# A change to a kernel

A Trainium2 kernel in Tile. Each change is traced through the code before it is run; then its result is given, and at the end why.

## The inputs

From the reference program:

~~~python
D_MODEL = 2048
BATCH = 1
SEQ = 512
DEPTH = 1
CHUNK = 64
N_META = 16
Q_BLOCK = 128
EPS = 1e-6
NEG_BIG = -1e30
MLA_HEADS = 8
Q_LORA = 512
KV_LORA = 512
NOPE_DIM = 128
ROPE_DIM = 64
V_DIM = 128
ROPE_THETA = 10000.0
SB_HEADS = 8
SB_HEAD_DIM = 128
A_WIDTH = MLA_HEADS * V_DIM
B_WIDTH = SB_HEADS * SB_HEAD_DIM
IN_SPLITS = (Q_LORA, KV_LORA, ROPE_DIM, B_WIDTH, B_WIDTH, B_WIDTH, D_MODEL, D_MODEL)
IN_COLS = sum(IN_SPLITS)
PEER_HEADS = 8
PEER_NKEYS = 128
PEER_N_EXPERTS = PEER_NKEYS * PEER_NKEYS
PEER_TOPK = 16
PEER_QDIM = 256
PEER_HALF = PEER_QDIM // 2
PEER_BLOCK = 128
kernel_name = "hybrid_mla_stickbreaking_peer_block"
_drawn_inputs = setup_inputs
def setup_inputs(seed: int = 0) -> dict:
    key = jax.random.key(seed)
    ks = jax.random.split(key, 20)
    f32 = jnp.float32
    def nrm(k, shape, scale):
        return jax.random.normal(k, shape, f32) * scale
    def gain(k, shape):
        return 1.0 + 0.05 * jax.random.normal(k, shape, f32)
    offsets = jax.random.randint(ks[1], (BATCH, 1), 0, 64) * CHUNK
    positions = (offsets + jnp.arange(SEQ, dtype=jnp.int32)[None, :]).astype(jnp.int32)
    return {
        "x": nrm(ks[0], (BATCH, SEQ, D_MODEL), 1.0),
        "positions": positions,
        "meta_tokens": nrm(ks[2], (N_META, D_MODEL), 1.0),
        "norm_mix_g": gain(ks[3], (DEPTH, D_MODEL)),
        "w_in": nrm(ks[4], (DEPTH, D_MODEL, IN_COLS), D_MODEL ** -0.5),
        "mla_q_norm_g": gain(ks[5], (DEPTH, Q_LORA)),
        "mla_w_uq": nrm(ks[6], (DEPTH, Q_LORA, MLA_HEADS * (NOPE_DIM + ROPE_DIM)), Q_LORA ** -0.5),
        "mla_kv_norm_g": gain(ks[7], (DEPTH, KV_LORA)),
        "mla_w_uk": nrm(ks[8], (DEPTH, KV_LORA, MLA_HEADS * NOPE_DIM), KV_LORA ** -0.5),
        "mla_w_uv": nrm(ks[9], (DEPTH, KV_LORA, MLA_HEADS * V_DIM), KV_LORA ** -0.5),
        "w_branch_a": nrm(ks[10], (DEPTH, A_WIDTH, D_MODEL), A_WIDTH ** -0.5),
        "w_branch_b": nrm(ks[11], (DEPTH, B_WIDTH, D_MODEL), B_WIDTH ** -0.5),
        "w_out": nrm(ks[12], (DEPTH, D_MODEL, D_MODEL), D_MODEL ** -0.5),
        "norm_ffn_g": gain(ks[13], (DEPTH, D_MODEL)),
        "peer_w_q": nrm(ks[14], (DEPTH, D_MODEL, PEER_HEADS * PEER_QDIM), D_MODEL ** -0.5),
        "peer_sub_keys": nrm(ks[15], (DEPTH, PEER_HEADS, 2, PEER_NKEYS, PEER_HALF), PEER_HALF ** -0.5),
        "peer_u": nrm(ks[16], (DEPTH, PEER_N_EXPERTS, D_MODEL), D_MODEL ** -0.5),
        "peer_v": nrm(ks[17], (DEPTH, PEER_N_EXPERTS, D_MODEL), 0.2),
        "final_norm_g": gain(ks[18], (D_MODEL,)),
    }
def setup_inputs(seed=0):
    import zlib
    import numpy as np
    out = dict(_drawn_inputs(seed))
    spreads = {}
    factors = {'mla_q_norm_g': 8.0, 'mla_kv_norm_g': 7.213, 'norm_ffn_g': 8.0}
    for name, (base, spread) in spreads.items():
        noise = np.random.default_rng([zlib.crc32(name.encode()), seed]).standard_normal(out[name].shape)
        drawn = base * np.exp(spread * noise) if base else spread * noise
        out[name] = __import__('jax').numpy.asarray(drawn.astype(out[name].dtype))
    for name, factor in factors.items():
        out[name] = (out[name] * factor).astype(out[name].dtype)
    return out
~~~

## The kernel

This version passes the check below. Parts that the changes do not touch are left out, as marked.

~~~python
import math
from contextlib import ExitStack
import numpy as np
import concourse.bass as bass
import concourse.tile as tile
from concourse import mybir
F32 = mybir.dt.float32
F32R = mybir.dt.float32r
BF16 = mybir.dt.bfloat16
F16 = mybir.dt.float16
I32 = mybir.dt.int32
U32 = mybir.dt.uint32
# ... lines 13 to 19 left out
P = 128
D = 2048
# ... lines 22 to 24 left out
LEN = SEQ + META
XW = 576
EPS = 1e-6
NEG = -1e30
H = 8
QL = 512
ROPE = 64
NK = 128
# ... lines 33 to 39 stand in the diff
NT = 3
GRP = 4
TB = 32
SB = 16
GW = 32768.0
# ... lines 45 to 51 stand in the diff
STEPS = [[(g, q) for q in ((0, 1), (4, 5), (2, 3))[i % DEEP] for g in range(i - DEEP + 1, i + 1) if 0 <= g < NG] +
         [(i, q) for q in STAY if i < NG] for i in range(NG + DEEP - 1)]
BLOCKS = [b for step in STEPS for b in step]
assert len(set(BLOCKS)) == len(BLOCKS) == 8 * NG
IN_SPLITS = (512, 512, 64, 1024, 1024, 1024, D, D)
OFFS = np.cumsum((0,) + IN_SPLITS)
CONST = {}
MIXER_CONST = ("tri", "perm", "neg", "qneg", "freq", "sign", "halfpi")
def _constants():
    p = np.arange(P)
    cols = {
        "ident": np.eye(P),
        "ones": np.ones((P, P)),
# ... lines 65 to 67 left out
        "qneg": np.where(p[:, None] < 64, NEG, 0.0) * np.ones((1, 64)),
        "freq": (10000.0 ** (-((p % 32) / 32.0)))[:, None],
        "sign": np.where(p % 64 < 32, -1.0, 1.0)[:, None],
        "iota": np.arange(TOPK)[None, :] * np.ones((P, 1)),
        "first": np.where(np.arange(TOPK) < 4, 16 * np.arange(TOPK), 48 + 4 * np.arange(TOPK))[None, :] * np.ones((P, 1)),
        "pad": np.zeros((P, 42)),
# ... lines 74 to 112 left out
def _order():
    todo = [(n, m) for m in range(KC) for n in ("ga", "gb")]
    out = [("kr", 0), ("sq", 0), ("sk", 0), ("sv", 0)]
    def gates(n):
        out.extend(todo.pop(0) for _ in range(n))
# ... lines 118 to 130 left out
def _layout(x, positions, meta_tokens, norm_mix_g, w_in, mla_q_norm_g, mla_w_uq, mla_kv_norm_g,
# ... lines 132 to 142 left out
    def tile_of(name, m, hf):
        c = slice(m * P, (m + 1) * P)
# ... lines 145 to 170 left out
        if name == "sub":
            s = sub.reshape(16, NK, P)[m * 8:(m + 1) * 8]
# ... lines 173 to 177 left out
    ut = u.reshape(NK, NK, 2, 8, P).transpose(0, 2, 4, 3, 1).reshape(NK * 2, P, 1024)
    vb = v.reshape(NG, GRP, P, 8, 256).transpose(0, 3, 2, 1, 4).reshape(NG, 8, P, 1024)
    vb = np.stack([vb[b] for b in BLOCKS])
# ... lines 181 to 185 left out
    return {"front": front, "ut": c(ut), "vb": c(vb), "u": c(u), "v": c(v), "xt": c(xt),
            "pos": c(pos[None]), "gains": c(gains), "const": CONST_ARR[0], "const_m": CONST_ARR[1],
            "sel": c(np.concatenate([np.arange(P)[:, None] // (P // n) == np.arange(n)[None, :] for n in PARTS],
                                    axis=1).astype(np.float32)),
            "iota": c(np.broadcast_to(np.arange(P, dtype=np.float32), (P, P)))}
def _two_pi_pieces(scale):
    out, rest = [], 2.0 * math.pi * scale
    for _ in range(4):
# ... lines 194 to 198 left out
def body(tc, nc, a, dbg=None):
    V, S, T, G, SP = nc.vector, nc.scalar, nc.tensor, nc.gpsimd, nc.sync
    top = ExitStack()
    cp = top.enter_context(tc.tile_pool(name="const", bufs=1, side="left"))
    wp = top.enter_context(tc.tile_pool(name="weights", bufs=3, side="left"))
    pp = top.enter_context(tc.tile_pool(name="psum", bufs=8, space=PSUM))
    dp = top.enter_context(tc.tile_pool(name="dram", bufs=1, space=DRAM))
    def ps_tile(name="ps"):
        return pp.tile([P, 512], F32, name=name, tag="ps")
    more = {"n": 0, "pool": None, "of": (4, (1,)), "raw": None, "raws": 0}
    def raw_half():
        if more["raw"] is not None:
            more["raws"] += 1
            if more["raws"] % 5 == 0:
                return more["raw"].tile([P, 1024], F32, name="wr", bufs=1)
        return wp.tile([P, 1024], F32, name="wr", tag="wr", bufs=4)
    def wtile(src, eng=None, parts=False):
        more["n"] += 1
        extra = more["pool"] is not None and more["n"] % more["of"][0] in more["of"][1]
        w_ = more["pool"] if extra else wp
        raw = raw_half()
        hi = w_.tile([P, 1024], F32R, name="wh", tag="wh")
        lo = w_.tile([P, 1024], F32R, name="wl", tag="wl")
        def load(s):
            SP.dma_start(raw[:, s], src[:, s])
            more["last"] = S.activation(hi[:, s], raw[:, s], AF.Copy)
            more["lo"] = (eng or V).tensor_sub(lo[:, s], raw[:, s], hi[:, s].bitcast(F32))
            if eng is not G:
                more["vlo"] = more["lo"]
        if parts:
            return hi, lo, load
        load(slice(0, 1024))
        return hi, lo
    def front(name, m=0, hf=0, eng=None, parts=False):
        return wtile(a["front"][FIDX[(name, m, hf)]], eng, parts)
    def mm3(ps, wh, wl, xh, xl, start, stop):
        T.matmul(ps, wl, xh, start=start, stop=False)
        T.matmul(ps, wh, xl, start=False, stop=False)
        T.matmul(ps, wh, xh, start=False, stop=stop)
    def split(hi, lo, src, eng=None):
        S.activation(hi, src, AF.Copy)
# ... lines 240 to 245 left out
        for after in behind:
# ... lines 247 to 255 left out
    ident, ones = C("ident"), C("ones")
# ... lines 257 to 295 left out
    xq.tile([P, 48], F32, name="pad")
    XQ, QC = [(0, SEQ)], [(META, SEQ)]
    KCOLS = [(0, 264), (264, 264)]
    def proj(name, m, cols):
        pss = [ps_tile() for _ in cols]
        for hf in range(2):
            wh, wl = front(name, m, hf)
# ... lines 303 to 310 left out
    with tc.tile_pool(name="load", bufs=3, side="right") as lp:
# ... lines 312 to 319 left out
        for hf in range(2):
# ... lines 321 to 334 left out
        for c, raw in enumerate(raws):
            sq = S.activation(ssx if c == 0 else raw, raw, AF.Square)
            tc.add_manual_dep(sq.ins, more["xh"].ins.name, NOSYNC, reason="after the parts")
            if c:
                add = V.tensor_add(ssx, ssx, raw)
                tc.add_manual_dep(add.ins, more["xl"].ins.name, NOSYNC, reason="after the parts")
# ... lines 341 to 388 left out
        ps = ps_tile()
# ... lines 390 to 400 left out
        S.activation(out, t, AF.Exp, scale=-0.5, bias=ln14)
# ... lines 402 to 407 left out
    class Banks(list):
        scale = None
    at16 = iter(range(len(ORDER)))
    def proj_n(name, m, cols):
# ... lines 412 to 414 left out
        wh, wl = (wp.tile([P, D], F16, name=x, tag=x) for x in ("wh", "wl"))
        st = sums[i // 2]
        sc = st[:, 6 + i % 2:7 + i % 2]
        for hf in range(2):
# ... lines 419 to 431 left out
        pss.scale = st[:, 8 + i % 2:9 + i % 2]
# ... lines 433 to 436 left out
        for ps, (c0, n) in zip(pss, cols):
# ... lines 438 to 448 left out
        def tile(self, shape, dt, name, tag=None, bufs=None):
            return {"rs_v": cos_t, "rs_r": sin_t, "rs_t": krs}[name][:, :SEQ]
# ... lines 451 to 453 left out
        V.scalar_tensor_tensor(gain_n, g_, float(D), g_, ALU.mult, ALU.mult, accum_out=gsq)
        ps = ps_tile()
# ... lines 456 to 466 left out
    with tc.tile_pool(name="again", bufs=1, side="left") as again:
# ... lines 468 to 534 left out
        ps = ps_tile()
# ... lines 536 to 587 left out
        for (g0, tl), ps in zip(SG, pss):
# ... lines 589 to 596 left out
        S.activation(ex, ex, AF.Ln, bias=ones[:, :1])
# ... lines 598 to 632 left out
        ps = ps_tile()
# ... lines 634 to 647 left out
        ps = ps_tile()
# ... lines 649 to 653 left out
        ps = ps_tile()
# ... lines 655 to 665 left out
        for _ in range(n):
# ... lines 667 to 674 left out
    def rotary():
# ... lines 676 to 681 left out
        tc.add_manual_dep(first.ins, more["scales"].ins.name, NOSYNC, reason="behind the next scales")
# ... lines 683 to 700 left out
        ln_exp(S.activation(cos_t, k0, AF.Sin, scale=-1.0, bias=C("halfpi")))
# ... lines 702 to 751 left out
        hi, lo = (wp.tile([P, D], F16, name=x, tag=x)[:, :1024] for x in ("wh", "wl"))
# ... lines 753 to 757 left out
    lq.tile([P, 48], F32, name="pad")
# ... lines 759 to 787 left out
    def values(hf, between=lambda t: None):
# ... lines 789 to 792 left out
        for t in range(5):
            c0 = META + t * P if t < 4 else 0
            ps = ps_tile()
            for k in range(4):
                wh, wl = ws[k // 2]
# ... lines 798 to 811 left out
    def lora(w, j, xh_, xl_, cols):
        wh, wl = w
# ... lines 814 to 821 left out
    def mla_r(hf, w=None):
# ... lines 823 to 840 left out
        (ps,) = lora(w, 0, cqh, cql, [(0, SEQ)])
        scaled(qnh, qnl, ps, q_inv[:, 2 + h:3 + h])
        yield
        for ps, (c0, n) in zip(lora(w, 1, ckh, ckl, KCOLS), KCOLS):
# ... lines 845 to 884 left out
    def mla_y(h):
        pt = pts.pop(h)
        hs = slice(h % 4 * P, (h % 4 + 1) * P)
        py = ps_tile()
# ... lines 889 to 891 left out
        for bs in ((0,), (4,), (1,), (2, 3), None):
            new = None
            if bs is not None:
                ps = ps_tile()
                new, at = [], 0
                for b in bs:
                    i0, c0 = (0, 0) if b == 4 else (b, META + b * P)
                    for i in range(i0, 4):
                        o = at + (i - i0) * P
                        T.transpose(ps[:, o:o + P], pt[:, PO[i] + c0:PO[i] + c0 + P], ident)
                    new.append((b, i0, slice(at, at + SEQ - i0 * P)))
                    at += SEQ - i0 * P
                lp.tile([P, 16], F32, name="pad", bufs=1)
                th = lp.tile([P, SEQ], F32R, name="th", bufs=2)
                tl_ = lp.tile([P, SEQ], F32R, name="tl_", bufs=2)
                split(th[:, :at], tl_[:, :at], ps[:, :at])
                new = (new, th, tl_)
            yield
            if pend is not None:
                vnh, vnl = vn[h // 4]
                _, th, tl_ = pend
# ... lines 913 to 917 left out
        if h < H - 2:
            S.activation(ya[:, h], py, AF.Copy)
# ... lines 920 to 927 left out
    def branch_tile(i):
        raw = raw_half()
        SP.dma_start(raw, a["front"][FIDX[(*branch[i], 0)]])
        hi, lo = (wp.tile([P, D], F16, name=x, tag=x)[:, :1024] for x in ("wh", "wl"))
# ... lines 932 to 956 left out
    def more_b(ahead=True):
# ... lines 958 to 963 left out
            o["ps"] = ps_tile()
        wh, wl = o["w"]
        for k in (2 * o["j"], 2 * o["j"] + 1):
            s = slice(k * P, (k + 1) * P)
            mm3(o["ps"], wh[:, s], wl[:, s], ybh[:, k], ybl[:, k], k == 0, k == 7)
# ... lines 969 to 971 left out
        if o["j"] == 4:
            t = lp.tile([P, SEQ], F32, name="pb", tag=("t1", "t2")[o["m"] % 2], bufs=1)
            i = KC + o["m"]
            S.activation(t, o["ps"], AF.Copy, scale=b_inv[:, i:i + 1])
            S.dma_start(pb_d[o["m"]], t)
            o["m"], o["j"] = o["m"] + 1, 0
    def fill(*counts):
        for n_ in counts:
            for _ in range(n_):
# ... lines 981 to 1011 left out
    V.reduce_sum(mg_inv, peak, axis=AX.X)
# ... lines 1013 to 1055 left out
    def wo_parts(m):
        wh, wl = wparts[m] = [wp.tile([P, D], F16, name=x, tag=x) for x in ("wh", "wl")]
        for hf in range(2):
            o = slice(hf * 1024, (hf + 1) * 1024)
            scaled(wh[:, o], wl[:, o], wraw.pop((m, hf)), wst[m // 2][:, 6 + m % 2:7 + m % 2])
    for m in range(KC):
# ... lines 1062 to 1067 left out
        wh, wl = branch_tile(m)
        ps = ps_tile()
        for k in range(8):
            s = slice(k * P, (k + 1) * P)
            mm3(ps, wh[:, s], wl[:, s], yah[:, k], yal[:, k], k == 0, k == 7)
# ... lines 1073 to 1076 left out
        if m == 10:
            for _ in wo_ready(0):
# ... lines 1079 to 1085 left out
        G.tensor_add(ga, ga, pb)
        S.activation(mgh[:, m], ga, AF.Copy)
        V.tensor_sub(mgl[:, m], ga, mgh[:, m])
    sp2.tile([P, 16], F32, name="pad")
    ln_exp(*sg)
    stage.close()
    yap.close()
    xp_ = top.enter_context(tc.tile_pool(name="natural", bufs=1, side="right"))
    xg = xp_.tile([P, D], F32, name="xg")
    xgb = xp_.tile([P, D], F32, name="xgb")
    hgp = hgs.enter_context(tc.tile_pool(name="hg", bufs=1, side="right"))
    hgh = hgp.tile([P, KC, SEQ], F32R, name="hgh")
# ... lines 1098 to 1103 stand in the diff
            pt_ = ps_tile()
            ms = slice(m * P, (m + 1) * P)
            for j, w in enumerate((P, P, PARTS[1])):
                T.transpose(pt_[:w, j * P:(j + 1) * P], gr[:, j * P:j * P + w], ident)
            for j, x_ in enumerate((xg, xgb)):
                S.activation(x_[:, ms], pt_[:, j * P:(j + 1) * P], AF.Copy)
            xc = (op.tile([P, P], F32, name="xc") if last is None else last)[:PARTS[1]]
            S.activation(xc, pt_[:PARTS[1], 2 * P:3 * P], AF.Copy)
            S.dma_start(xc_d[:, :, ms], xc[:, None, :].to_broadcast([PARTS[1], P // PARTS[1], P]))
        for m in range(KC):
# ... lines 1114 to 1117 left out
            wh, wl = wparts.pop(m)
# ... lines 1119 to 1124 left out
            for kk in range(KC):
                if kk == KC - 2:
                    next(later, None)
                s = slice(kk * P, (kk + 1) * P)
                mm3(ps, wh[:, s], wl[:, s], mgh[:, kk], mgl[:, kk], kk == 0, kk == KC - 1)
# ... lines 1130 to 1137 left out
            S.activation(hgh[:, m], xr, AF.Copy, scale=gm)
            V.scalar_tensor_tensor(hgl[:, m], xr, gm, hgh[:, m].bitcast(F32), ALU.mult, ALU.subtract)
            if m < KC - 1:
                sq = rh_ if m == 0 else op.tile([P, SEQ], F32, name="hsq")
                G.tensor_mul(sq, xr, xr)
                if m:
                    G.tensor_add(rh_, rh_, sq)
            gr = op.tile([P, 2 * P + PARTS[1]], F32, name="gr", bufs=3) if m < KC - 1 else gr_last
            V.tensor_scalar(gr[:, :P], xr[:, TA:], gm, None, ALU.mult)
            V.tensor_scalar(gr[:, P:2 * P].rearrange("p (t r) -> p t r", t=PARTS[0]),
                            xr[:, ND:ND + PARTS[0], None].to_broadcast([P, PARTS[0], P // PARTS[0]]), gm, None, ALU.mult)
            V.tensor_scalar(gr[:, 2 * P:], xr[:, ND + PARTS[0]:TA], gm, None, ALU.mult)
            late.append((m, gr))
            if m % 2 == 0 and m:
                for _ in range(2):
# ... lines 1153 to 1157 left out
    if dbg is not None and "h1" in dbg:
        SP.dma_start(dbg["h1"], ht_d)
    rt = ExitStack()
    rp = rt.enter_context(tc.tile_pool(name="routes", bufs=1, side="left"))
    act = rp.tile([P, P], F32, name="act")
    gw_all = rp.tile([P, 4, P], F32, name="gw_all")
    eo = rp.tile([P, P], I32, name="eo")
    actb = rp.tile([P, NB], F32, name="actb")
# ... lines 1166 to 1172 stand in the diff
    v1, i1 = (lists[:, c * D // 2:(c + 1) * D // 2].rearrange("p (t h k) -> p t h k", t=4, h=16) for c in range(2))
    i1 = i1.bitcast(U32)
    def top16(vals, idx, src, n):
        wk = rk.tile([P, NK], F32, name="wk")[:, :n]
        V.max(vals[:, :8], src)
        V.max_index(idx[:, :8], vals[:, :8], src)
        V.match_replace(wk, vals[:, :8], src, -3.0e38)
        V.max(vals[:, 8:], wk)
# ... lines 1181 to 1188 left out
    def spread_rows():
# ... lines 1190 to 1192 left out
        for j, nt in enumerate(PARTS):
            t = slice(AT[j], AT[j + 1])
            for to, of in ((eob, eob_d), (gwb, gwb_d)):
                SP.dma_start(to[:, t], of[t].rearrange("t (r k) -> (t r) k", k=nt))
    def route(ti, n, pool):
# ... lines 1198 to 1201 left out
        for h0 in range(0, H, n):
            hs = slice(2 * h0, 2 * (h0 + n))
# ... lines 1204 to 1207 left out
            for x0, a0, na, nb in ((0, 0, 4, 16), (64, 4, 12, 4)):
                V.tensor_tensor(cand[:, :, x0:x0 + na * nb].rearrange("p h (a b) -> p h a b", b=nb),
                                vv[:, :, 0, a0:a0 + na, None].to_broadcast([P, n, na, nb]),
                                vv[:, :, 1, None, :nb].to_broadcast([P, n, na, nb]), ALU.add)
# ... lines 1212 to 1224 left out
            V.tensor_copy(pf, tp[:, :, :, None].to_broadcast(twice))
# ... lines 1226 to 1230 left out
            V.tensor_tensor(pb, p15[:, :, :, None].to_broadcast(twice), p12[:, :, :, None].to_broadcast(twice), ALU.subtract)
            yield
            for c, (place, op_) in enumerate(((pf, ALU.is_ge), (pb, ALU.is_equal))):
                for h in range(0, n, 2):
# ... lines 1235 to 1237 left out
                    V.tensor_tensor(oh.rearrange("p h k (a t) -> p (h k) a t", t=2),
                                    place[:, h:h + 2].rearrange("p h k t -> p (h k) t")[:, :, None].to_broadcast(pairs),
                                    tables[:, c].rearrange("p (a t) -> p a t", t=2)[:, None].to_broadcast(pairs), op_)
                    yield
                    V.tensor_tensor(oh, oh, key[:, :, None, :].to_broadcast(shp), ALU.mult)
# ... lines 1243 to 1247 left out
            V.scalar_tensor_tensor(e_[:, h0:h1], ef[:, 0, h0:h1], float(NK), ef[:, 1, h0:h1], ALU.mult, ALU.add)
            if ti == 3:
                V.tensor_copy(eo[:, h0 * TOPK:h1 * TOPK], e_[:, h0:h1].rearrange("p h k -> p (h k)"))
                gs["known"] = h1 * TOPK
            yield
        ev = e_.rearrange("p h k -> p (h k)")
        gw = gw_all[:, ti].rearrange("p (h k) -> p h k", k=TOPK)
        V.tensor_tensor(gw, tv, tv[:, :, :1].to_broadcast(sh2), ALU.subtract)
        S.activation(gw, gw, AF.Exp, scale={2: rcol[:, 3:], 3: rcol[:, :1]}.get(ti, 1.0))
        sm = pool.tile([P, H], F32, name="gsum", bufs=1)
        V.reduce_sum(sm, gw, axis=AX.X)
        V.reciprocal(sm, sm)
        V.tensor_tensor(gw, gw, sm[:, :, None].to_broadcast(sh2), ALU.mult)
# ... lines 1261 to 1281 stand in the diff
    WFIRST = 4
    rows = {}
    def send():
        n = gs["sent"]
        src, part, k = todo[n]
        if gs["gated"] and gs["six"] is None:
            gs["six"] = n + 3
        assert part or src == "v" or k < gs["known"]
        if n < NW:
            tag = ("rows", "early")[n % 2]
        elif gs["six"] is not None and gs["six"] <= n < OWN:
            tag = ("rows", "hin", "gin")[(n - gs["six"]) % 3]
        else:
            tag = ("rows", "hin")[(n - NW) // 2 % 2] if n < OWN else "rows"
# ... lines 1296 to 1298 left out
        elif n >= NV and turn == 4:
            row = gs["pool"].tile([P, D], F32, name="row", bufs=1)
        elif tag == "early":
            row = gs["early"].tile([P, D], F32, name="row", tag="row")
# ... lines 1303 to 1308 left out
        G.indirect_dma_start(out=row, out_offset=None, in_=a[src],
                             in_offset=bass.IndirectOffsetOnAxis(ap=idx, axis=0))
        rows[n] = row
        gs["sent"] += 1
    def row_step(mark, lead):
        n = gs["done"]
        while gs["sent"] < min(len(todo), n + lead):
            if gs["early"] is not None and gs["sent"] >= NW:
                break
            send()
        (src, part, k), row = todo[n], rows.pop(n)
        last = k == (P, *PARTS)[part] - 1
        x, w, t = (xgb, actb, slice(AT[part - 1], AT[part])) if part else (xg, act, slice(0, P))
        wk = w[:, t.start + k:t.start + k + 1]
        if src == "u":
            ins = V.scalar_tensor_tensor(row, row, 1.0, x, ALU.mult, ALU.mult, accum_out=wk)
        elif k == 0:
            ins = V.tensor_scalar(x, row, wk, None, ALU.mult)
        else:
            ins = V.scalar_tensor_tensor(x, row, wk, x, ALU.mult, ALU.add)
        tc.add_manual_dep(ins.ins, mark.ins.name, NOSYNC, reason="keeps the gathers spread")
        gs["done"] += 1
        if src == "u" and last:
            S.activation(w[:, t], w[:, t], AF.Gelu, scale=rcol[:, part:part + 1])
            V.tensor_mul(w[:, t], w[:, t], gwb[:, t] if part else gw_all[:, 3])
            if part == 1:
                G.dma_start(xgb, xc_d.rearrange("t r d -> (t r) d"))
        if (src, part, k) == ("v", 0, P - 5):
            gs["part1"] = columns(1)
        if (src, part, k) == ("v", 0, P - 3):
            V.tensor_copy(gw_all.rearrange("p a b -> p (a b)"), gs["part1"])
    def columns(part):
        ps = ps_tile()
        nt, t = PARTS[part - 1], slice(AT[part - 1], AT[part])
# ... lines 1343 to 1347 left out
    with tc.tile_pool(name="score", bufs=2, side="left") as sp_:
# ... lines 1349 to 1352 left out
        def raw_in():
            t = xn.tile([P, ND], F32, name="xn")
            G.dma_start(t, ht_d[len(raws)][:, :ND])
            raws.append(t)
        sk = {}
        def keys_in(half):
            wr_ = raw_half()
            sk["now"] = sp_.tile([P, 8, 2 * NK], F32R, name="skhl", bufs=1)
            SP.dma_start(wr_, a["front"][FIDX[("sub", half, 0)]])
            split(sk["now"][:, :, :NK], sk["now"][:, :, NK:], wr_.rearrange("p (h n) -> p h n", n=NK))
        def scores(hc, qh, ql):
            both = sk["now"][:, hc % 8]
            sc = sp_.tile([P, 4, NK], F32, name="sc")
            pss = [ps_tile() for _ in range(2)]
            for tp, ps in enumerate(pss):
                for j in range(2):
                    t = slice((2 * tp + j) * P, (2 * tp + j + 1) * P)
                    o = j * 2 * NK
                    T.matmul(ps[:, o:o + 2 * NK], qh[:, t], both, start=True, stop=False)
                    T.matmul(ps[:, o:o + NK], ql[:, t], both[:, :NK], start=False, stop=True)
            if hc == 7:
                keys_in(1)
            for tp, ps in reversed(list(enumerate(pss))):
                o = ps.rearrange("p (t c n) -> p t c n", c=2, n=NK)
                s2 = sc[:, 2 * tp:2 * tp + 2]
                S.activation(s2, o[:, :, 1], AF.Copy)
                V.tensor_add(s2, s2, o[:, :, 0])
            S.dma_start(sc_d[:, :, hc].rearrange("t p n -> p t n"), sc[:, :NT])
            top16(v1[:, 3, hc], i1[:, 3, hc], sc[:, 3], NK)
            if hc > 2:
                for _ in range((4, 0, 0, 6)[hc % 4]):
                    next(early, None)
# ... lines 1385 to 1393 stand in the diff
            raw_in()
        for hc in range(16):
            ps = ps_tile()
            for hf in range(2):
                wh, wl = wq.pop((hc, hf)) if (hc, hf) in wq else front("wq", hc, hf, G if hf and hc != 1 else V)
                if hf:
                    early_row(hc)
                for k in range(8):
                    s = slice(k * P, (k + 1) * P)
                    kk = hf * 8 + k
                    mm3(ps, wh[:, s], wl[:, s], hgh[:, kk], hgl[:, kk], kk == 0, kk == KC - 1)
                    if (hc, kk) == (0, 3):
# ... lines 1406 to 1408 left out
            qf = sp_.tile([P, SEQ], F32, name="qf", bufs=2) if hc < 2 else ps
            if hc == 1:
# ... lines 1411 to 1417 left out
            if hc < 2:
                V.tensor_mul(qf[:, :ND], ps[:, :ND], rh_[:, :ND])
                V.tensor_copy(qf[:, ND:], ps[:, ND:])
            if hc == 0:
                natural(*last_natural, sp_.tile([P, 4, NK], F32, name="sc")[:, 0])
            if hc == 1:
                V.memset(rh_[:, TA - P:ND], 1.0)
            split(qh, ql, qf)
            late.append((hc, qh, ql))
            if hc == 3:
                pt_ = ps_tile()
                rr = sp_.tile([P, 4, NK], F32, name="sc")
                for j, nt in enumerate(PARTS):
                    V.tensor_copy(rr[:, j].rearrange("p (t r) -> p t r", t=nt),
                                  rh_[:, ND + AT[j]:ND + AT[j + 1], None].to_broadcast([P, nt, P // nt]))
                for j, src in enumerate((rh_[:, TA:], rr[:, 0], rr[:, 1], rh_[:, TA - P:TA])):
                    T.transpose(pt_[:, j * P:(j + 1) * P], src, ident)
                V.tensor_copy(rcol, pt_.rearrange("p (j q) -> p j q", q=P)[:, :, 0])
            if 1 < hc < 15:
                wq[hc + 1, 0] = front("wq", hc + 1, 0, G)
            if hc:
# ... lines 1439 to 1445 stand in the diff
        ps0 = ps_tile()
        u_half(ps0, 0, 0)
        scores(*late.pop(0))
        while gs["done"] < NW:
            early_row(16)
        ahead_rows.close()
        gs["early"] = None
    vi = rt.enter_context(tc.tile_pool(name="vi", bufs=2, side="left"))
    def hin_tile():
        return vi.tile([P, D], F32, name="hin", tag="hin")[:, :GRP * ND].rearrange("p (j t) -> p j t", t=ND)
    up = stage.enter_context(tc.tile_pool(name="up", bufs=2, side="left"))
# ... lines 1457 to 1460 left out
    S.activation(iota_b, iota_f[:, :, None].to_broadcast([P, P, 2]), AF.Copy)
    keys_b = gr_last[:, P:2 * P].bitcast(F16).rearrange("p (c t) -> p c t", c=2)
    more_oh = up.tile([P, 2, 2, P, 2], F16, name="more_oh", bufs=1)
    ohs = [x[:, i] for x in (rh_.bitcast(F16).rearrange("p (i c k t) -> p i c k t", i=2, c=2, t=2), more_oh) for i in range(2)]
    wos = up.tile([P, 3, 2, P, 2], F16, name="wos", bufs=1)
    piece = up.tile([P, P], F16, name="piece", bufs=1)
    wt = up.tile([P, 2, P], F32, name="wt", bufs=1)
    def after_gelu(ins):
        if "gelu" in more:
            tc.add_manual_dep(ins.ins, more["gelu"].ins.name, NOSYNC, reason="not before its block")
    def gates_of(ti):
        ef = keys[ti]
        ps = ps_tile()
        for j, src in enumerate((ef[:, 0].rearrange("p h k -> p (h k)"), ef[:, 1].rearrange("p h k -> p (h k)"),
                                 gw_all[:, ti])):
            T.transpose(ps[:, j * P:(j + 1) * P], src, ident)
        S.activation(keys_b, ps[:, :2 * P].rearrange("p (c t) -> p c t", c=2), AF.Copy)
# ... lines 1478 to 1486 left out
        for p in range(m + 4):
            if p < m:
                V.tensor_tensor(ohs[p % 4], keys_b[:, :, None, 2 * p:2 * p + 2].to_broadcast([P, 2, P, 2]),
                                iota_b[:, None].to_broadcast([P, 2, P, 2]), ALU.is_equal)
# ... lines 1491 to 1493 left out
            if q0 >= 0 and q0 % 2 == 0 and q0 < m:
# ... lines 1495 to 1501 left out
                banks.append((bank, ti * P + 2 * q0, min(4, n - 2 * q0)))
            if p < m:
                for t in range(2):
                    for c in range(2):
                        after_gelu(S.activation(wos[:, p % 3, c, :, t], ohs[p % 4][:, 0, :, t], AF.Copy,
                                                scale=wt[:, c, 2 * p + t:2 * p + t + 1]))
    banks = []
    def gate_out(hold=3):
        for _ in range(min(2, len(banks))):
            if banks[0][1] % TB == 0 and len(banks) < hold:
                return
            ps, tok, w = banks.pop(0)
            b, o = tok // TB, tok % TB
            wb = min(TB, ND - b * TB)
            if o == 0:
                gb["now"] = [vi.tile([P, D], F32, name="gb", tag="gin")[:, :NK // 2 * wb]
                             .rearrange("p (g b j t) -> p g b j t", b=wb // SB, j=GRP, t=SB) for _ in range(2)]
            for hf, half in enumerate(gb["now"]):
                after_gelu(S.activation(half[:, :, o // SB, :, o % SB:o % SB + w],
                                        ps.rearrange("p (t f g j) -> p f g j t", t=4, f=2, j=GRP)[:, hf, :, :, :w],
                                        AF.Copy, scale=1.0 / GW))
                if o + w == wb:
                    for q in range(2):
                        g0 = hf * NG // 2 + q * NG // 4
                        b0 = b * TB // SB
                        G.dma_start(g_d[g0:g0 + NG // 4, :, b0:b0 + wb // SB].rearrange("g p b j t -> p g (b j t)"),
                                    half[:, q * NG // 4:(q + 1) * NG // 4].rearrange("p g b j t -> p g (b j t)"))
    routed = []
    spare_cols = [x[:, :, ND:ND + NK].bitcast(F32) for x in (hgh, hgl)]
# ... lines 1531 to 1533 left out
    def routing():
        for j, ti in enumerate(TURNS):
            if j + 1 < NT:
                scores_in(j + 1)
            for hc in range(16):
                top16(v1[:, ti, hc], i1[:, ti, hc], spare_cols[j % 2][:, hc], NK)
# ... lines 1540 to 1546 left out
    def gating():
        for _ in range(NT):
# ... lines 1549 to 1555 left out
        while banks:
            gate_out(1)
            yield
        gs["gated"] = True
    for _ in early:
# ... lines 1561 to 1563 left out
    def in_order(ins):
        tc.add_manual_dep(ins.ins, more["lo"].ins.name, NOSYNC, reason="not before its place")
# ... lines 1566 to 1575 left out
    def rows_due(pos):
        while gs["done"] < np.interp(pos, PACE[0], PACE[1]):
            n = gs["done"]
            row_step(more["lo"], 6 if gs["six"] is not None and gs["six"] + 1 <= n < OWN - 6 else 4 if n < OWN - 4 else 3)
    n = 0
    more["pool"] = stage.enter_context(tc.tile_pool(name="weights_u", bufs=1, side="left"))
    for e in range(NK):
# ... lines 1583 to 1585 left out
        if e == NK - 5:
            assert next(steps, steps) is steps and next(gate_steps, steps) is steps
            assert gs["done"] >= OWN
            group_in(0)
        ps = ps_tile() if e else ps0
        for hf in range(2):
            if (e, hf) != (0, 0):
                u_half(ps, e, hf)
            next(gate_steps, None)
            if (e, hf) == (NK - 2, 0):
                gated(*held[0])
                parts = {0: [vi.tile([P, D], F32R, name=x, tag=t)[:, 32:32 + GRP * VW].rearrange("p (j t) -> p j t", t=VW)[:, :, :ND]
                             for x, t in (("vah", "gin"), ("val", "hin"))]}
                split(*parts[0], held.pop(0)[0])
                group_in(1)
            if hf == 0:
# ... lines 1602 to 1608 stand in the diff
    assert gs["done"] == NU
    more["pool"] = None
    stage.close()
    hgs.close()
    fin = ExitStack()
    ap2 = fin.enter_context(tc.tile_pool(name="acc", bufs=1, side="right", reuse_waits="tile"))
    vp = fin.enter_context(tc.tile_pool(name="vp", bufs=2, side="left", reuse_waits="tile"))
    more["of"] = 4, (0,)
    more["pool"] = fin.enter_context(tc.tile_pool(name="weights_v", bufs=1, side="left", reuse_waits="tile"))
    more["raw"] = more["pool"]
    acc = ap2.tile([P, KC, SEQ], F32, name="acc")
    sel = ap2.tile([P, NB], F32, name="sel")
    def group_split(g):
        if not parts.get("pad"):
            parts["pad"] = vp.tile([P, 32], F32, name="pad", bufs=1)
# ... lines 1624 to 1627 left out
    gs["pool"] = vp
    ssf, rf = lists[:, :SEQ], lists[:, SEQ:2 * SEQ]
    def fin_add(c, t0, t1, first):
        t = slice(t0, t1)
        sq = ssf if first else vp.tile([P, SEQ], F32, name="fsq", tag="one", bufs=1)
        S.activation(sq[:, t], acc[:, c, t], AF.Square)
        if not first:
            V.tensor_add(ssf[:, t], ssf[:, t], sq[:, t])
# ... lines 1636 to 1638 left out
    def by_gain(keep):
        while len(squared) > keep:
            c, t = squared.pop(0)
            S.activation(acc[:, c, t], acc[:, c, t], AF.Copy, scale=gain("fin")[:, c:c + 1])
    def fin_out(t0, t1):
        rstd(rf[:, t0:t1], ssf[:, t0:t1], t1 - t0, D, vi, ("hin", "gin", "hin"))
        by_gain(0)
        for c0, n in ((0, 1), (1, 2), (3, 3), (6, 3), (9, 3), (12, 2), (14, 1), (15, 1)):
            o = acc[:, c0:c0 + n, t0:t1]
            V.tensor_mul(o, o, rf[:, None, t0:t1].to_broadcast([P, n, t1 - t0]))
            SP.dma_start(a["out"][c0:c0 + n, :, t0:t1].rearrange("k p t -> p k t"), acc[:, c0:c0 + n, t0:t1])
    def fin_end():
        small = [vp.tile([P, SEQ], F32, name=x, tag="one", bufs=1) for x in ("small",)][0]
        v, r0, t, rc = (small[:TOK, 4 * i:4 * i + 3] for i in range(4))
        by_gain(0)
        outs = [rw.tile([P, D], F32, name="row") for _ in range(2)]
        banks = {}
# ... lines 1656 to 1667 stand in the diff
        S.activation(t, ss, AF.Ln, scale=1.0 / D, bias=C("eps")[:TOK])
        V.tensor_scalar(v, ss, 1.0 / D, EPS, ALU.mult, ALU.add)
        S.activation(r0, t, AF.Exp, scale=-0.5)
        V.tensor_mul(t, r0, r0)
        V.tensor_mul(t, t, v)
        V.tensor_scalar(t, t, -0.5, 1.5, ALU.mult, ALU.add)
# ... lines 1674 to 1686 stand in the diff
    banks_of, begun, done = {}, {STAY[0] * 2 + c for c in range(4)}, []
    def residual(c, dst, t):
        ld = S.dma_start(dst, ht_d[c][:, t])
        tc.add_manual_dep(ld.ins, more["last"].ins.name, NOSYNC, reason="keeps the loads spread")
    RES = {**{3 + c: c for c in range(6)}, **{9 + c: 12 + c for c in range(4)}, **{13 + c: 6 + c for c in range(6)}}
    at = 0
    for i, step in enumerate(STEPS):
        if i == 2:
            S.dma_start(sel, a["sel"])
        for qi, (g, q8) in enumerate(step):
            if at == len(BLOCKS) - 11:
                assert gs["done"] == len(todo)
                ln_exp(more["last"])
                for j, y in enumerate((gw_all.rearrange("p a b -> p (a b)"), columns(2))):
                    t = slice(ND + AT[j], ND + AT[j + 1])
                    V.tensor_add(acc[:, :, t], acc[:, :, t], y.rearrange("p (c t) -> p c t", c=KC))
                for c in range(0, KC, 4):
                    ps = ps_tile()
                    for j in range(4):
                        T.transpose(ps[:, j * P:(j + 1) * P], xg[:, (c + j) * P:(c + j + 1) * P], ident)
# ... lines 1707 to 1713 stand in the diff
                gated(*held[i + 1])
            c = RES.get(i)
            if c is not None and c // 2 in STAY:
                if qi == 0:
                    residual(c, acc[:, c], slice(0, SEQ))
            elif c is not None:
                if qi == 0:
                    hres = vp.tile([P, ND], F32, name="hres", tag="one", bufs=1)
                    residual(c, hres, slice(0, ND))
                    residual(c, acc[:, c, ND:], slice(ND, SEQ))
                if qi == 6:
                    V.tensor_add(acc[:, c, :ND], acc[:, c, :ND], hres)
            for dc in range(2):
# ... lines 1727 to 1737 left out
                for j in range(GRP):
                    s = slice(j * 256 + dc * P, j * 256 + (dc + 1) * P)
                    mm3(ps[:, :ND], wh[:, s], wl[:, s], ah[:, j], al[:, j], j == 0 and not goes_on,
                        j == GRP - 1 and not stays)
                if stays:
                    banks_of[c] = ps
                    mark = more["lo"]
                elif c not in begun:
                    begun.add(c)
                    mark = S.activation(acc[:, c, :ND], ps[:, :ND], AF.Copy)
                else:
                    mark = V.tensor_add(acc[:, c, :ND], acc[:, c, :ND], ps[:, :ND])
                n += 1
                while gs["done"] < len(todo) and gs["done"] - NU <= np.interp(n, *PACE_V):
                    row_step(mark, 4 if gs["done"] >= NV else 3)
                if g == NG - 1 and not stays:
                    fin_add(c, 0, ND, not done)
                    done.append(c)
            if at == len(BLOCKS) - 8:
                fin_out(ND, SEQ)
    assert sorted(done) == list(range(KC))
# ... lines 1759 to 1762 left out
def kernel(**inputs):
# ... lines 1764 to 1767 left out
    aps = {k: nc.dram_tensor(k, v.shape, mybir.dt.from_np(v.dtype), kind="ExternalInput").ap()
           for k, v in arrays.items()}
    aps["out"] = nc.dram_tensor("out", (KC, P, SEQ), F32, kind="ExternalOutput").ap()
    aps["out_t"] = nc.dram_tensor("out_t", (2, ND, 512), F32, kind="ExternalOutput").ap()
# ... lines 1772 to 1775 left out
    y[:ND, ROWS[0] * P:(ROWS[-1] + 1) * P] = np.concatenate(list(np.asarray(r.results[0]["out_t"])), axis=1)
    return np.ascontiguousarray(y).reshape(1, SEQ, D)
~~~

## The check

Each version is built for the chip and then run in the instruction-level simulator with its race detector on. The run must end, and the outputs must be finite and agree with the reference within bounds. A version can fail by a data race, a semaphore race, a deadlock, NaN or inf, wrong values, a read of memory that it has not written, or a refusal by the build. The simulator fills memory that was never written with NaN and refuses most reads of bytes that still belong to an earlier tile. Tile gives a tile its slot at its first write; tiles of one tag take their slots in the order in which the code first writes them, while other ready work may be reordered; a deadlock over slots is found when the kernel is built.

## Change 1, to the kernel above

~~~diff
--- before.py
+++ after.py
@@ -33,7 +33,7 @@
 NE = NK * NK
 TOPK = 16
 TA = SEQ - P
-PARTS = (32, 16)
+PARTS = (32, 32)
 NB = sum(PARTS)
 AT = tuple(sum(PARTS[:j]) for j in range(len(PARTS) + 1))
 ND = TA - NB
@@ -45,7 +45,8 @@
 QS = 5
 NG = NK // GRP
 VW = 384
-TOK = ND // 3
+TOK = -(-ND // 3)
+T0 = [min(i * TOK, ND - TOK) for i in range(3)]
 ROWS = tuple(range(6, 14))
 STAY = (6, 7)
 DEEP = 3
@@ -1098,6 +1099,7 @@
     hgl = hgp.tile([P, KC, SEQ], F32R, name="hgl")
     rh_ = hgp.tile([P, SEQ], F32, name="rh_")
     gr_last = hgp.tile([P, 2 * P + PARTS[1]], F32, name="gr_last")
+    hgp.tile([P, 48], F32, name="pad")
     with tc.tile_pool(name="outp", bufs=2, side="right") as op:
         late = []
         def natural(m, gr, last=None):
@@ -1166,7 +1168,7 @@
     gwb = rp.tile([P, NB], F32, name="gwb")
     eob = rp.tile([P, NB], I32, name="eob")
     rcol = rp.tile([P, 4], F32, name="rcol")
-    rp.tile([P, 7], F32, name="pad")
+    rp.tile([P, 23], F32, name="pad")
     lists = rp.tile([P, D], F32, name="lists")
     stage = ExitStack()
     rk = stage.enter_context(tc.tile_pool(name="rank", bufs=1, side="right"))
@@ -1261,21 +1263,21 @@
         if ti == NT - 1:
             V.tensor_copy(er, ev)
     def u_half(ps, e, hf):
-        wh, wl = wtile(a["ut"][2 * e + hf], G if hf and (e % 2 or e < NK // 2) else V)
+        wh, wl = wtile(a["ut"][2 * e + hf], G if hf or (e % 2 and e < NK // 2) else V)
         for kc in range(8):
             s = slice(kc * P, (kc + 1) * P)
             kk = hf * 8 + kc
             mm3(ps[:, :ND], wh[:, s], wl[:, s], hgh[:, kk, :ND], hgl[:, kk, :ND], kk == 0, kk == KC - 1)
     gs = {"sent": 0, "done": 0, "known": 0, "pool": None, "early": None, "gated": False, "six": None}
     NR = P + NB
-    NW = 22
+    NW = 32
     def in_turn(src, rest):
         n = P - rest
         return [(src, 0, k) for k in range(n)] + [(src, 1, k) for k in range(PARTS[0])] + \
             [(src, 0, k) for k in range(n, P)] + [(src, 2, k) for k in range(PARTS[1])]
     todo = in_turn("u", 12) + in_turn("v", 8)
     NU = NR + 20
-    PACE = (0, 60, 116, NK - 0.5), (NW, 90, NR + 3.5, NU)
+    PACE = (0, 60, 116, NK - 0.5), (NW, 104, NR + 3.5, NU)
     PACE_V = (0, 280, 488), (0, 82, 2 * NR - NU)
     OWN = NR
     NV = OWN + 29
@@ -1385,9 +1387,10 @@
             if hc == WFIRST:
                 while gs["sent"] < 3:
                     send()
-        def early_row(hc):
-            if hc > WFIRST + 1 and gs["done"] < NW:
-                row_step(more["vlo"], 4)
+        def early_row(hc, n=1):
+            for _ in range(n):
+                if hc > WFIRST + 1 and gs["done"] < NW:
+                    row_step(more["vlo"], 4)
         late = []
         wq = {(hc, hf): front("wq", hc, hf) for hc in range(1) for hf in range(2)}
         for _ in range(8):
@@ -1439,7 +1442,7 @@
                 scores(*late.pop(0))
             if hc == 0:
                 keys_in(0)
-            early_row(hc)
+            early_row(hc, 2)
             if hc == 1:
                 norming.close()
                 gs["early"] = ahead_rows.enter_context(tc.tile_pool(name="ahead", bufs=2, side="left"))
@@ -1602,7 +1605,7 @@
                 rows_due(e)
             for _ in range(1 + (hf and e % 2) if e > 2 else 0):
                 next(steps, None)
-        hb = up.tile([P, ND], F32, name="hb")
+        hb = up.tile([P, 336], F32, name="hb")[:, :ND]
         more["gelu"] = S.activation(hb, ps[:, :ND], AF.Gelu)
         S.dma_start(h_d[g][:, e % GRP], hb)
         rows_due(e + 0.5)
@@ -1656,12 +1659,12 @@
         def turned(hf, tt):
             ps = banks[hf, tt] = ps_tile()
             for j in range(4):
-                T.transpose(ps[:TOK, j * P:(j + 1) * P], acc[:, ROWS[hf * 4 + j], tt * TOK:(tt + 1) * TOK], ident)
+                T.transpose(ps[:TOK, j * P:(j + 1) * P], acc[:, ROWS[hf * 4 + j], T0[tt]:T0[tt] + TOK], ident)
         for tt in range(3):
             turned(0, tt)
         ps = ps_tile()
         for tt in range(3):
-            T.matmul(ps[:TOK, tt:tt + 1], ssf[:, tt * TOK:(tt + 1) * TOK], ones[:, :1], start=True, stop=True)
+            T.matmul(ps[:TOK, tt:tt + 1], ssf[:, T0[tt]:T0[tt] + TOK], ones[:, :1], start=True, stop=True)
         for tt in range(3):
             turned(1, tt)
         ss = ps[:TOK, :3]
@@ -1674,13 +1677,13 @@
         V.tensor_mul(rc, r0, t)
         rps = ps_tile()
         for tt in range(3):
-            T.matmul(rps[:, tt * TOK:(tt + 1) * TOK], rc[:, tt:tt + 1].to_broadcast([TOK, P]), ident[:TOK, :TOK],
+            T.matmul(rps[:, T0[tt]:T0[tt] + TOK], rc[:, tt:tt + 1].to_broadcast([TOK, P]), ident[:TOK, :TOK],
                      start=True, stop=True)
         for i, (c0, n) in enumerate(((14, 1), (15, 1), (0, 1), (1, 1), (2, 2), (4, 2))):
             hf, tt = divmod(i, 3)
             y = outs[hf][:TOK, tt * 512:(tt + 1) * 512]
             S.activation(y, banks[hf, tt][:TOK], AF.Copy, scale=rc[:, tt:tt + 1])
-            G.dma_start(a["out_t"][hf, tt * TOK:(tt + 1) * TOK], y)
+            G.dma_start(a["out_t"][hf, tt * TOK:T0[tt] + TOK], y[tt * TOK - T0[tt]:])
             o = acc[:, c0:c0 + n, :ND]
             V.tensor_mul(o, o, rps[:, None, :ND].to_broadcast([P, n, ND]))
             SP.dma_start(a["out"][c0:c0 + n, :, :ND].rearrange("k p t -> p k t"), o)
@@ -1707,7 +1710,7 @@
                     V.tensor_add(acc[:, c:c + 4, TA:], acc[:, c:c + 4, TA:], ps.rearrange("p (j t) -> p j t", t=P))
                     for j in range(4):
                         fin_add(c + j, ND, SEQ, c + j == 0)
-            wh, wl = wtile(a["vb"][at], G if at % 4 == 3 else V)
+            wh, wl = wtile(a["vb"][at], G if at % 2 else V)
             at += 1
             ready = (3, 5)[i] if i < 2 else QS
             if i + 1 < NG and qi == ready:
~~~

### Trace

1. Hunks in diff order.
- `PARTS` (32,16) to (32,32): NB 48 to 64, AT (0,32,64), ND 336 to 320, NR 176 to 192, NU 212, OWN 192, NV 221. Touches `gr`, `gr_last`, `xc`, `sel`, `actb`, `gwb`, `eob`, `columns`.
- `TOK` 112 to 107; new `T0`.
- New unwritten `pad` [P,48] in `hgp`.
- `pad` in `rp` 7 to 23 columns.
- `u_half`: engine of the `lo` subtraction, G or V.
- `NW` 22 to 32; `PACE` middle point 90 to 104.
- `early_row` gains a count; the call at the end of each `hc` takes 2.
- `hb` allocated 336 wide, used `[:, :ND]`.
- `turned`, the `ssf` matmul, the `rps` matmul and the `out_t` DMA use `T0`.
- V phase: `lo` subtraction on G for every odd `at`.

2. Shapes from `PARTS`. `gr` is [P, 288]; the third transpose writes `pt_[:32, 256:384]`. `P // PARTS[1]` = 4, and `xc_d.rearrange("t r d -> (t r) d")` gives 32·4 = 128 rows, provided `xc_d` is sized from `PARTS`; that line is left out. `columns(2)` yields KC·32 = 512 columns, exactly one bank, the size `columns(1)` fills for `gw_all`. `sel` is built from `PARTS` in `_layout`, 64 columns, equal to NB. `spare_cols` is `ND:ND + NK` = 320:448, inside 512. The token at 320..447 of `hgh` is no longer read by `u_half`, which reads `:ND`. These shapes fit.

3. Gate blocks. `wb = min(TB, ND - b * TB)`: 320 = 10·32, so every block has wb = 32, `wb // SB` = 2, and `gb` uses 64·32 = 2048 columns, the whole tile. The last token tile (256..319) has 64 tokens, a multiple of 4. `V.memset(rh_[:, TA - P:ND], 1.0)` covers 256:320. `hin_tile` uses 4·320 = 1280 columns; `vah` uses 32 + 4·384 = 1568 of 2048. All in range.

4. `T0`. -(-320//3) = 107; `ND - TOK` = 213; T0 = [0, 107, 213]. The tiles are 0:107, 107:214, 213:320; token 213 lies in two tiles. The transposes write `ps[:107, j*128:(j+1)*128]`, 128 columns, fp32. Each tile goes to its own bank `banks[hf, tt]`. Six such banks plus `ps` and `rps` make 8, the same count as before the change, equal to `bufs=8`.

5. `out_t` DMA. tt=0: rows 0:107 from `y[0:]`, 107 rows. tt=1: rows 107:214 from `y[0:]`. tt=2: rows 214:320, 106 rows, from `y[214-213:]` = `y[1:]`, partitions 1..106, tokens 214..319. Each row is written once and all 320 are covered. A DMA source starting at partition 1 is a plain SBUF read through dim 0. No overlap in DRAM.

6. `rps` matmuls. Outputs are columns 0:107, 107:214, 213:320, all `start=True, stop=True`, fp32 with `ident[:107, :107]`. Does the overlap on column 213 accumulate? The Trainium skill, PSUM page, states that a first matmul clears the bank's written-bits, leaves data alone and overwrites its own output, and that matmuls complete in program order. So column 213 is overwritten by tt=2 with `rc[0, 2]`, the scale of token 213, equal in value to `rc[106, 1]`; earlier columns keep their data. The free size becomes odd (107) and starts become odd (107, 213). Operands are fp32, not float32r; element alignment holds at any fp32 index. The Trainium skill does not say that an fp32 matmul needs an even count; the neighbouring `ssf` matmul has a single output column at offsets 0, 1, 2, so odd counts and odd offsets are accepted for this dtype. Legal on the printed evidence.

7. Early rows. Before: hf call plus end call for hc 6..15, 20 rows, and 2 more in the closing `while`. After: 3 per hc, done = 30 after hc = 15, then 2 in the `while`. `send` asserts `k < gs["known"]` for u rows of part 0. With lead 4, a step at done = n sends up to index n+3, capped at NW-1 = 31. By hand: hc=6 steps n = 0,1,2, highest k = 5 (before: 4); hc=7 k = 8; hc=8 k = 11; hc=9 k = 14; at hc=10 the hf call has n = 12, k = 15; the end call of hc=10 has n = 13, 14, so k = 16, 17. `known` is `h1 * TOPK`. The first sends at hc = WFIRST need known ≥ 3, so at least 16 from then. Index 16 is needed at the end of hc=10, after `scores(9)`. Before the change, k = 16 was first needed at n = 13, the end of hc=12. `early` is advanced in `scores` by (4,0,0,6)[hc%4]: 6 at hc 3, 4 at 4, 6 at 7, 4 at 8, 6 at 11. The first batch at `scores(3)`, traced in hc=4, matches four score lists, two heads, so known = 32 if the group is two heads; then k ≤ 31 is exactly covered, and NW = 32 sits on that bound. The group size passed to `route(3, ...)` is left out; four lists per advance cycle point to two heads. The assert holds under that reading.

8. Row tags. For n < NW rows alternate `rows` and `early` (`bufs=2`). With lead 4, at most four rows are live, two per tag, unchanged in pattern. `row_step` stops sending at NW while `early` is open, and the `while` drains to 32 before `ahead_rows.close()`. After that, until `gs["six"]` or OWN is reached, the tag is `(n - NW) // 2 % 2`, relative to NW. No new slot cycle.

9. Pace in the U phase. Points (0,32), (60,104), (116,195.5), (127.5,212). At e = 123 the assert needs done ≥ 192: interp(122.5) ≈ 195.5 + 6.5/11.5·16.5 ≈ 204.8. At 127.5 done = 212 = NU. The order is 116 u rows of part 0, then part 1 at indices 116..147. Index 116 is sent near done = 112 or less, position about 60 + 8/1.634 ≈ 65. Before: part 1 also began at 116, with slope 89.5/56 from 90, position about 74. Is `eob` written by then? `spread_rows` must be traced first; its call is left out. `steps` advances 1 at hf 0 and 1 or 2 at hf 1, so 2.5 per e on average, about 155 steps by e = 65; `er` is copied for `ti == NT - 1`, and `TURNS` is left out. All 128 of `known` are needed near done = 112 as well, long after `early` is drained. This stays open as a risk.

10. V pace. `PACE_V` ends at 2·192 − 212 = 172 at n = 488; the assert at `at` = 245 has n = 490, so all 384 rows are done. `NV` = OWN + 29 moves with NR.

11. Engines. `G.tensor_sub` reads and writes SBUF only, and G is used for this operation elsewhere with float32r output. `more["vlo"]` is set only for V; in `u_half` e = 0, hf = 0 still uses V. Tile orders the readers.

12. Space. `gr_last` +64 B, `hgp` pad +192 B, `actb`/`gwb`/`eob` +192 B, `rp` pad +64 B; `hb` is held at 336, ND-sized tiles shrink. Growth is small; the total cannot be formed.

13. Weighing. No printed line gives a certain fault. The riskiest new access is the overlapping `rps[:, T0[tt]:T0[tt] + TOK]` write, closed by `start=True` and in-order matmuls. Remaining risks, in order of meeting: the `known` assert, SBUF space, the earlier use of `eob`. The forecast is a pass.

Verdict before the run: it passes the check (chance of passing: 66 in 100).

### Result

The version passed the check. It also gave the right result on a Trainium2 chip.

## Why change 1 passed

A near version read memory that it had not written, or went out of bounds:

~~~text
RuntimeError: Attempt to read data for psum tensor ps_34277 (id: 805) accessed memory that's potentially conflicting with
  - ps_34120 (line 208, 
~~~

From that version to this one:

~~~diff
--- before.py
+++ after.py
@@ -46,6 +46,6 @@
 NG = NK // GRP
 VW = 384
-CUTS = [ND * i // 3 for i in range(4)]
-TOK = max(b - a for a, b in zip(CUTS, CUTS[1:]))
+TOK = -(-ND // 3)
+T0 = [min(i * TOK, ND - TOK) for i in range(3)]
 ROWS = tuple(range(6, 14))
 STAY = (6, 7)
@@ -1657,15 +1657,13 @@
         outs = [rw.tile([P, D], F32, name="row") for _ in range(2)]
         banks = {}
-        wide = [b - a for a, b in zip(CUTS, CUTS[1:])]
         def turned(hf, tt):
             ps = banks[hf, tt] = ps_tile()
-            t = slice(CUTS[tt], CUTS[tt + 1])
             for j in range(4):
-                T.transpose(ps[:wide[tt], j * P:(j + 1) * P], acc[:, ROWS[hf * 4 + j], t], ident)
+                T.transpose(ps[:TOK, j * P:(j + 1) * P], acc[:, ROWS[hf * 4 + j], T0[tt]:T0[tt] + TOK], ident)
         for tt in range(3):
             turned(0, tt)
         ps = ps_tile()
         for tt in range(3):
-            T.matmul(ps[:wide[tt], tt:tt + 1], ssf[:, CUTS[tt]:CUTS[tt + 1]], ones[:, :1], start=True, stop=True)
+            T.matmul(ps[:TOK, tt:tt + 1], ssf[:, T0[tt]:T0[tt] + TOK], ones[:, :1], start=True, stop=True)
         for tt in range(3):
             turned(1, tt)
@@ -1680,13 +1678,11 @@
         rps = ps_tile()
         for tt in range(3):
-            w = wide[tt]
-            T.matmul(rps[:, CUTS[tt]:CUTS[tt + 1]], rc[:w, tt:tt + 1].to_broadcast([w, P]), ident[:w, :w],
+            T.matmul(rps[:, T0[tt]:T0[tt] + TOK], rc[:, tt:tt + 1].to_broadcast([TOK, P]), ident[:TOK, :TOK],
                      start=True, stop=True)
         for i, (c0, n) in enumerate(((14, 1), (15, 1), (0, 1), (1, 1), (2, 2), (4, 2))):
             hf, tt = divmod(i, 3)
-            w = wide[tt]
-            y = outs[hf][:w, tt * 512:(tt + 1) * 512]
-            S.activation(y, banks[hf, tt][:w], AF.Copy, scale=rc[:w, tt:tt + 1])
-            G.dma_start(a["out_t"][hf, CUTS[tt]:CUTS[tt + 1]], y)
+            y = outs[hf][:TOK, tt * 512:(tt + 1) * 512]
+            S.activation(y, banks[hf, tt][:TOK], AF.Copy, scale=rc[:, tt:tt + 1])
+            G.dma_start(a["out_t"][hf, tt * TOK:T0[tt] + TOK], y[tt * TOK - T0[tt]:])
             o = acc[:, c0:c0 + n, :ND]
             V.tensor_mul(o, o, rps[:, None, :ND].to_broadcast([P, n, ND]))
~~~

The weak place is in `fin_end`. `ss = ps[:TOK, :3]` is read whole by `S.activation(t, ss, AF.Ln, ...)` and by `V.tensor_scalar(v, ss, ...)`. With ND = 336 the three token tiles were 112 wide each and filled that rectangle. ND = 320 does not divide by three. The change keeps the tiles equal: `TOK` = 107 and `T0` = [0, 107, 213]. So `T.matmul(ps[:TOK, tt:tt + 1], ssf[:, T0[tt]:T0[tt] + TOK], ...)` writes partitions 0 to 106 in all three columns, and token 213 is computed twice.

The near version had `CUTS` = [0, 106, 213, 320], so `wide` = [106, 107, 107] with `TOK` = 107. Its matmul wrote `ps[:wide[tt], tt:tt + 1]`, which left partition 106 of column 0 unwritten while `ss` still covered it. The deciding rule is the check's: most reads of bytes that still belong to an earlier tile are refused, and this one was. All `ps_tile()` tiles share the eight `ps` slots. The message names `ps_34277` and `ps_34120` but no instruction; they are likely this `ps` and an earlier holder of its slot, with the `Ln` or the `tensor_scalar` as reader. The near version on a chip: not run.

The trace in hindsight. Step 4 computed `T0` and full-width tiles, which is what decided it, but it followed only the transposes. No step compared the read `ss = ps[:TOK, :3]` with the `ssf` matmul that writes it, and that is the access the near version broke; step 13 ranked the `rps` overlap riskiest instead. Step 7 guessed a group of two heads. Steps 2 (`xc_d`), 9 (`spread_rows`, `TURNS`) and 12 (space total) rested on left-out lines. The result settles those doubts: the `known` assert held, the space fitted, `eob` was written before its earlier use, and the 107-wide fp32 matmuls at starts 107 and 213 built and gave right values.

To carry over. When a size no longer divides evenly into its tiles, compare every read that spans all tiles at the widest extent, such as `ps[:TOK, :3]`, with the partitions that each tile's write covers.
